# A change to a kernel

A Trainium2 kernel in Tile for eight cores. Each change is traced through the code before it is run; then its result is given, and at the end why.

## The inputs

From the reference program:

~~~python
D_MODEL = 2048
BATCH = 1
SEQ = 512
DEPTH = 1
D_MIX = D_MODEL
ROPE_THETA = 10000.0
RMS_EPS = 1e-6
NEG_INF = -1e30
TINY = 1e-30
Q_BLOCK = 128
WIDTH_A = D_MIX // 2
HEAD_DIM_A = 128
N_HEADS_A = WIDTH_A // HEAD_DIM_A
N_KV_A = 2
GROUP_A = N_HEADS_A // N_KV_A
KV_A = N_KV_A * HEAD_DIM_A
CMP_BLOCK = 32
CMP_STRIDE = 16
CMP_HIDDEN = 256
SEL_BLOCK = 64
SEL_TOPK = 16
SEL_Q_CHUNK = 32
WIN_A = 512
FORCE_SCORE = 1e4
WIDTH_B = D_MIX - WIDTH_A
HEAD_DIM_B = 64
N_HEADS_B = WIDTH_B // HEAD_DIM_B
N_KV_B = 2
GROUP_B = N_HEADS_B // N_KV_B
KV_B = N_KV_B * HEAD_DIM_B
WIN_B = 128
IN_SIZES = (WIDTH_A, KV_A, KV_A, KV_A, KV_A, KV_A, KV_A, WIDTH_A, 3 * N_HEADS_A,
            WIDTH_B, KV_B, KV_B, WIDTH_B)
D_IN = 2 * WIDTH_A + 6 * KV_A + 3 * N_HEADS_A + 2 * WIDTH_B + 2 * KV_B
kernel_name = 'nsa_swa_sink_hybrid_block'
_drawn_inputs = setup_float32
def setup_float32(seed: int = 0) -> dict:
    key = jax.random.key(0)
    ks = jax.random.split(key, 12)
    def nrm(k, shape, scale):
        return jax.random.normal(k, shape, jnp.float32) * scale
    flat_in = CMP_BLOCK * HEAD_DIM_A
    return {
        'x': nrm(ks[0], (BATCH, SEQ, D_MODEL), 1.0),
        'w_in': nrm(ks[1], (DEPTH, D_MODEL, D_IN), D_MODEL ** -0.5),
        'cmp_k_w1': nrm(ks[2], (DEPTH, flat_in, CMP_HIDDEN), flat_in ** -0.5),
        'cmp_k_w2': nrm(ks[3], (DEPTH, CMP_HIDDEN, HEAD_DIM_A), CMP_HIDDEN ** -0.5),
        'cmp_v_w1': nrm(ks[4], (DEPTH, flat_in, CMP_HIDDEN), flat_in ** -0.5),
        'cmp_v_w2': nrm(ks[5], (DEPTH, CMP_HIDDEN, HEAD_DIM_A), CMP_HIDDEN ** -0.5),
        'cmp_k_pos': nrm(ks[6], (DEPTH, CMP_BLOCK, HEAD_DIM_A), 0.1),
        'cmp_v_pos': nrm(ks[7], (DEPTH, CMP_BLOCK, HEAD_DIM_A), 0.1),
        'sinks': nrm(ks[8], (DEPTH, N_HEADS_B), 1.0),
        'w_out': nrm(ks[9], (DEPTH, D_MIX, D_MODEL), D_MIX ** -0.5),
        'norm_g': 1.0 + nrm(ks[10], (DEPTH, D_MODEL), 0.01),
        'final_g': 1.0 + nrm(ks[11], (D_MODEL,), 0.01),
    }
def setup_float32(seed=0):
    import zlib
    import numpy as np
    out = dict(_drawn_inputs(seed))
    spreads = {}
    factors = {'cmp_k_w1': 2.782,
     'cmp_k_w2': 2.803,
     'cmp_k_pos': 8.0,
     'cmp_v_pos': 12.824,
     'sinks': 36.586,
     'norm_g': 8.0,
     'final_g': 33.758}
    for name, (base, spread) in spreads.items():
        noise = np.random.default_rng([zlib.crc32(name.encode()), seed]).standard_normal(out[name].shape)
        drawn = base * np.exp(spread * noise) if base else spread * noise
        out[name] = __import__('jax').numpy.asarray(drawn.astype(out[name].dtype))
    for name, factor in factors.items():
        out[name] = (out[name] * factor).astype(out[name].dtype)
    return out
def setup_inputs():
    return {k: jnp.asarray(v).astype(jnp.bfloat16) for k, v in setup_float32(0).items()}
~~~

## The kernel

This version passes the check below.

~~~python
import contextlib
import numpy as np
import concourse.bass as bass
from concourse import mybir
from concourse.libnrt import PhysicalAddress, get_dma_mask_from_physical, logical_to_physical_core_id
bf = mybir.dt.bfloat16
fh = mybir.dt.float16
f32 = mybir.dt.float32
AF = mybir.ActivationFunctionType
OP = mybir.AluOpType
AX = mybir.AxisListType
RG = [list(range(8))]
NEG = -1e30
def input_shard_spec():
    a = ("core_a", "core_b", "hbm")
    return {
        "cmp_k_w1": (None, a, None),
        "cmp_v_w1": (None, a, None),
        "cmp_k_pos": (None, a, None),
        "cmp_v_pos": (None, a, None),
        "sinks": (None, ("core_a", "core_b")),
        "w_out": (None, None, a),
        "final_g": (a,),
    }
def _tables():
    import ml_dtypes
    tok = np.stack([np.r_[np.arange(0, 128), np.arange(384, 512)],
                    np.r_[np.arange(128, 256), np.arange(256, 384)]])
    inv128 = 10000.0 ** (-np.arange(0, 128, 2) / 128)
    inv64 = 10000.0 ** (-np.arange(0, 64, 2) / 64)
    a128 = np.concatenate([inv128, inv128])[:, None]
    a64 = np.concatenate([inv64] * 4)[:, None]
    tq = np.zeros((2, 128, 4, 256), np.float32)
    for th in range(2):
        t = tok[th][None, :]
        tq[th, :, 0] = np.cos(a128 * t)
        tq[th, :, 1] = np.sin(a128 * t) * np.where(np.arange(128) < 64, 1, -1)[:, None]
        tq[th, :, 2] = np.cos(a64 * t)
        tq[th, :, 3] = np.sin(a64 * t)
    ab = np.zeros((8, 128, 2), np.float32)
    ab[:, :, 0] = 1.0
    ab[2:4, :, 0] = 0.0
    ab[2:4, :, 1] = 1.0
    tkb = np.zeros((8, 128, 2, 2, 32), np.float32)
    tkb[:, :, 0] = 1.0
    for th in range(2):
        for s in range(2):
            t = tok[th][s * 128:(s + 1) * 128][:, None]
            tkb[6 + th, :, 0, s] = np.cos(t * inv64[None])
            tkb[6 + th, :, 1, s] = np.sin(t * inv64[None])
    q, k = np.arange(128)[:, None], np.arange(128)[None]
    tu = np.concatenate([np.where(k <= q, 0, NEG), np.where(k > q, 0, NEG)], 1)
    cm = np.zeros((2, 128, 66), np.float32)
    for th in range(2):
        for s in range(2):
            c = np.arange(32)[None]
            ok = (c * 16 + 31 <= tok[th][s * 128:(s + 1) * 128][:, None]) & (c < 31)
            cm[th, :, s * 32:(s + 1) * 32] = np.where(ok, 0, NEG)
            cm[th, :, 64 + s] = ok.any(1)
    p64 = np.zeros((128, 128), np.float32)
    for m in range(128):
        if m % 64 < 32:
            p64[m + 32, m] = -1
        else:
            p64[m - 32, m] = 1
    cb = p64.astype(np.float16)
    b16 = ml_dtypes.bfloat16
    return (tq.reshape(2, 128, 1024).astype(np.float16), ab, tkb.reshape(8, 128, 128).astype(np.float16), tu.astype(b16), cm.astype(b16), cb)
def kernel(tc, ins, outs):
    nc = tc.nc
    out = outs[0][0].rearrange("(n p) d -> n p d", p=128)
    x = ins["x"][0]
    w_in = ins["w_in"][0]
    tq_d, ab_d, tkb_d, tu_d, cm_d, cb_d = [nc.inline_tensor(a, name="ct%d" % n) for n, a in enumerate(_tables())]
    sp, pe, dve, act, pool = nc.sync, nc.tensor, nc.vector, nc.scalar, nc.gpsimd
    vpid = dve.partition_id()
    vg = vpid // 4
    vth = vpid % 2
    ppid = pe.partition_id()
    pth = ppid % 2
    qpid = pool.partition_id()
    qth = qpid % 2
    Dep, Cls, Rsn = mybir.DependencyInfo, mybir.DependencyClass, mybir.DependencyReason
    def nosync(a, b):
        return
    def after(a, b):
        tc.add_manual_dep(a.ins, b.ins.name, Dep(Cls.Sync, Rsn.DATA), reason="gate")
    ET = mybir.EngineType
    with tc.sbuf_pool(name="sb", bufs=1) as sb, tc.sbuf_pool(name="wk", bufs=2) as wk, \
            tc.psum_pool(name="ps", bufs=2) as ps, contextlib.ExitStack() as stack, \
            tc.manual_schedule(engines={ET.PE, ET.DVE, ET.Activation, ET.SP, ET.Pool}):
        def mm_bank(shape, dt=f32):
            return ps.tile(shape, dt, name="mm", tag="mm", bufs=2)
        def ss_bank(shape, dt=f32):
            return ps.tile(shape, dt, name="ss", tag="ss", bufs=2)
        def tt_bank():
            return ps.tile([128, 8, 128], fh, name="tt", tag="tt", bufs=2)
        def tt32_bank(shape):
            return ps.tile(shape, f32, name="tt32", tag="tt", bufs=2)
        cexp = sb.tile([128, 2], f32, name="cexp")
        dve.memset(cexp[:], -0.5)
        ep = sb.tile([128, 2, 8], f32, name="ep")
        dve.memset(ep[:], 1e-6 / 8)
        ep2 = sb.tile([128, 16], f32, name="ep2")
        dve.memset(ep2[:], 1e-6 / 16)
        junk = sb.tile([128, 8], f32, name="junk")
        idt = sb.tile([128, 128], fh, name="idt")
        pm = sb.tile([128, 128], fh, name="pm")
        idh, pm64 = idt[:], pm[:]
        act.activation(junk[:, 0:2], cexp[:], AF.Abs_reciprocal_sqrt)
        gr = sb.tile([16, 128], bf, name="gr")
        gr2 = sb.tile([8, 128], bf, name="gr2")
        pool.dma_start(out=gr[:], in_=ins["norm_g"][0].rearrange("(k p) -> k p", p=128))
        pool.memset(idh, 0.0)
        pool.affine_select(out=idh, in_=idh, compare_op=OP.not_equal, fill=1.0, base=0, pattern=[[-1, 128]], channel_multiplier=1)
        pool.dma_start(out=gr2[0:4], in_=ins["cmp_k_pos"][0])
        pool.dma_start(out=gr2[4:8], in_=ins["cmp_v_pos"][0])
        xt = sb.tile([128, 2, 2048], bf, name="xt", tag="xt", bufs=1)
        xrow = x.rearrange("(n p) d -> n p d", p=128)
        w4 = w_in.rearrange("(k p) n -> p k n", p=128)
        wkk = sb.tile([128, 16, 256], bf, name="wkk", tag="w", bufs=4)
        for arm in tc.SwitchCoreId([ET.SP], n=128):
            par = arm.logical % 2
            rk = arm.logical % 8
            ck = rk // 2 * 256 + rk // 6 * 256 + 1024
            for c in range(0, 2048, 512):
                sp.dma_start(out=xt[:, 0, c:c + 512], in_=xrow[par, :, c:c + 512])
            sp.dma_start(out=xt[:, 1, 0:1024], in_=xrow[3 - par, :, 0:1024])
            sp.dma_start(out=wkk[:, 0:4], in_=w4[:, 0:4, ck:ck + 256])
            sp.dma_start(out=xt[:, 1, 1024:2048], in_=xrow[3 - par, :, 1024:2048])
            for k in range(4, 16, 4):
                sp.dma_start(out=wkk[:, k:k + 4], in_=w4[:, k:k + 4, ck:ck + 256])
        pid = sp.partition_id()
        ci = pid // 2
        th = pid % 2
        def load_w(name, col, parts=1, gate=None, tag="w", bufs=4):
            t = sb.tile([128, 16, 256], bf, name=name, tag=tag, bufs=bufs)
            n = 16 // parts
            for q in range(parts):
                load_part(t, col, q * n, (q + 1) * n, gate if q == 0 else None)
            return t
        def load_part(t, col, k0, k1, gate):
            d = sp.dma_start(out=t[:, k0:k1], in_=w4[:, k0:k1, bass.ds(col, 256)])
            if gate is not None:
                after(d, gate)
        i2 = pid // 4
        i3 = pid // 6
        tq = sb.tile([128, 4, 256], fh, name="tq")
        tqv = tq_d.rearrange("v p f -> p v f")[:, bass.ds(th, 1), :].rearrange("p v (a b) -> p (v a) b", a=4)
        sp.dma_start(out=tq[:, 0:2], in_=tqv[:, 0:2])
        ab = sb.tile([128, 2], f32, name="ab")
        sp.dma_start(out=ab[:], in_=ab_d.rearrange("v p f -> p v f")[:, bass.ds(pid, 1), :].rearrange("p v f -> p (v f)"))
        cv = ci * 512 + i2 * 652 + i3 * 652 + 1792
        wv = load_w("wv", cv, 4)
        tkb = sb.tile([128, 2, 2, 32], fh, name="tkb")
        sp.dma_start(out=tkb[:], in_=tkb_d.rearrange("v p f -> p v f")[:, bass.ds(pid, 1), :].rearrange("p v (a b c) -> p (v a) b c", a=2, b=2))
        tu = sb.tile([128, 256], bf, name="tu")
        sp.dma_start(out=tu[:], in_=tu_d[:, :])
        wqa = load_w("wqa", ci * 256, 2)
        w1 = sb.tile([128, 2, 4, 256], bf, name="w1")
        vr = sb.tile([128, 8, 2, 128], fh, name="vr")
        kr = sb.tile([128, 8, 256], fh, name="kr")
        hr = sb.tile([128, 8, 128], fh, name="hr")
        yr = [sb.tile([128, 8, 256], bf, name="yr%d" % s) for s in range(2)]
        yb = [sb.tile([128, 8, 256], bf, name="yb%d" % s) for s in range(2)]
        er = [sb.tile([128, 8, 130], f32, name="er%d" % t) for t in range(4)]
        cc = stack.enter_context(tc.collective(replica_groups=RG, shared_outs=[t[:] for t in (kr, vr, hr, *yr, *yb, *er)], sems=11))
        nsem = iter(cc.sems)
        def exchange(dst_ap, src_ap, dst, a2a=False):
            sem = next(nsem)
            if a2a:
                n = cc.remote_dma_broadcast_einops(dst_ap, src_ap, remote_sem=sem, rearrange="R p S f -> S p R f")
            else:
                n = cc.remote_dma_broadcast_einops(dst_ap, src_ap, remote_sem=sem, repeat="R p f -> S p R f")
            cc.wait_inc(sem, n, acquire=[dst[:]])
        wz_ = sb.tile([128, 512], fh, name="wz_")
        dve.memset(wz_[:], 0)
        KB = sb.tile([128, 2, 4, 128], fh, name="KB")
        VB = sb.tile([128, 2, 2, 2, 128], fh, name="VB")
        Pc = sb.tile([128, 4, 128], fh, name="Pc")
        hsv = sb.tile([128, 2, 128], fh, name="hsv")
        KC = sb.tile([128, 2, 2, 33, 4], fh, name="KC")
        mkA = sb.tile([128, 8, 256], fh, name="mkA")
        mkB = sb.tile([128, 8, 256], fh, name="mkB")
        mk = sb.tile([128, 6, 128], bf, name="mk")
        mk1 = sb.tile([128, 4, 128], bf, name="mk1")
        mk0 = sb.tile([128, 3, 256], bf, name="mk0")
        pool.memset(mkA[:, :, 128:256], 0)
        ones = sb.tile([128, 128], fh, name="ones")
        dve.memset(ones[:], 16.0)
        wrm = ps.tile([128, 512], f32, name="oA", tag="oA", bufs=1)
        def warm(n):
            for _ in range(n):
                pe.matmul(wrm[:], wz_[:, 0:128], wz_[:], start=True, stop=True)
        pe.matmul(wrm[:, 0:128], wz_[:, 0:128], wz_[:, bass.ds(pth * 128, 128)], start=True, stop=True)
        warm(1)
        ssq = sb.tile([128, 2, 8], f32, name="ssq")
        rst = sb.tile([128, 2], f32, name="rst")
        hT = sb.tile([128, 16, 2, 128], fh, name="hT")
        hR = sb.tile([128, 16, 2, 128], fh, name="hR")
        rB = sb.tile([128, 2, 128], fh, name="rB")
        gf = sb.tile([128, 16], f32, name="gf")
        pg = ss_bank([128, 16])
        def jn():
            return wk.tile([128, 512], bf, name="jn", bufs=3)
        def msq(s):
            ms = mss[s] = wk.tile([128, 1], f32, name="ms")
            dve.scalar_tensor_tensor(junk[:, 0:8], ssq[:, s], 1.0 / 2048, ep[:, 0], OP.mult, OP.add, accum_out=ms[:])
        def rsq(s):
            act.activation(rst[:, s:s + 1], mss[s][:], AF.Abs_reciprocal_sqrt)
        mss = {}
        def diag(s, eng):
            dg = wk.tile([128, 128], fh, name="dg")
            eng.tensor_scalar(dg[:], idh, rst[:, s:s + 1], None, OP.mult)
            dgs.append(dg)
        dgs = []
        dve.tensor_copy(junk[:, 2:4], wz_[:, bass.ds(vpid // 6, 2)])
        dve.tensor_copy(junk[:, 2:4], wz_[:, bass.ds(vg + vpid % 4, 2)])
        pool.tensor_copy(junk[:, 4:6], wz_[:, bass.ds(qth, 2)])
        pR = ps.tile([128, 3, 128], f32, name="pR", tag="oB", bufs=1)
        def spread(s, eng):
            pe.matmul(pR[:, s], ones[:], dgs[s][:], start=True, stop=True)
            eng(rB[:, s], pR[:, s])
        def norm(s, q, eng):
            eng.tensor_tensor(hT[:, 4 * q:4 * q + 4, s], hR[:, 4 * q:4 * q + 4, s], rB[:, s:s + 1].to_broadcast([128, 4, 128]), OP.mult)
        def sqd(s, a, b, j):
            dve.scalar_tensor_tensor(jn()[:, 0:b - a], xt[:, s, a:b], 1.0, xt[:, s, a:b], OP.mult, OP.mult, accum_out=ssq[:, s, j:j + 1])
        def sqa(s, a, b, j):
            act.activation(jn()[:, 0:b - a], xt[:, s, a:b], AF.Square, accum_out=ssq[:, s, j:j + 1])
        dve.memset(ssq[:], 0)
        sqp = wk.tile([128, 2, 512], bf, name="tz", bufs=2)
        pT = {}
        def tgroup(s, q):
            p = pT[s, q] = ((ss_bank, mm_bank, tt32_bank, tt32_bank), (ss_bank, mm_bank, ss_bank, tt32_bank))[s][q]([128, 4, 128])
            for k in range(4):
                kk = q * 4 + k
                pe.matmul(p[:, k], xt[:, s, kk * 128:(kk + 1) * 128], idh, start=True, stop=True)
        def evac(s, q, on_dve, parts=1, mid=None):
            p = pT[s, q]
            if on_dve:
                n = 4 // parts
                for a in range(0, 4, n):
                    dve.tensor_tensor(hR[:, q * 4 + a:q * 4 + a + n, s], p[:, a:a + n], gf[:, q * 4 + a:q * 4 + a + n].unsqueeze(2).to_broadcast([128, n, 128]), OP.mult)
            else:
                for k in range(4):
                    kk = q * 4 + k
                    if k == 2 and mid:
                        mid()
                    act.activation(hR[:, kk, s], p[:, k], AF.Copy, scale=gf[:, kk:kk + 1])
        def kpart(k0, k1):
            for k in range(k0, k1):
                for c in range(2):
                    pe.matmul(pk[:, c], wkk[:, k, c * 128:(c + 1) * 128], hR[:, k].rearrange("p s t -> p (s t)"), start=False, stop=(k == 15 and c == 1))
        tgroup(0, 0)
        pe.matmul(pg[:], gr[:], idh[0:16, 0:16], start=True, stop=True)
        tgroup(0, 1)
        tgroup(0, 2)
        tgroup(0, 3)
        for q in range(4):
            sqd(0, q * 512, q * 512 + 256, 2 * q)
            sqa(0, q * 512 + 256, q * 512 + 512, 2 * q + 1)
            if q == 1:
                dve.tensor_scalar(gf[:], pg[:], 1.0 / 16, None, OP.mult)
        evac(0, 0, True, 2)
        msq(0)
        evac(0, 1, False, 1, lambda: rsq(0))
        for c in range(2):
            pool.tensor_tensor(sqp[:, c], xt[:, 1, c * 512:c * 512 + 512], xt[:, 1, c * 512:c * 512 + 512], OP.mult)
        tgroup(1, 0)
        tgroup(1, 1)
        evac(1, 0, True, 2)
        diag(0, dve)
        evac(0, 2, True)
        evac(1, 1, False)
        pk = ps.tile([128, 2, 256], f32, name="pk", tag="oA", bufs=1)
        for st in range(2):
            for k in range(4):
                for c in range(2):
                    pe.matmul(pk[:, c, st * 128:st * 128 + 128], wkk[:, k, c * 128:(c + 1) * 128], hR[:, k, st], start=(k == 0 and c == 0 and st == 0), stop=False)
        spread(0, act.copy)
        tgroup(1, 2)
        tgroup(1, 3)
        pe.matmul(pR[:, 2, 0:8], gr2[:], idh[0:8, 0:8], start=True, stop=True)
        evac(0, 3, False)
        evac(1, 2, True)
        evac(1, 3, True)
        for q in range(3):
            norm(0, q, pool)
        for c in range(2):
            dve.tensor_scalar(jn()[:], sqp[:, c], 1.0, 0.0, OP.mult, OP.add, accum_out=ssq[:, 1, c:c + 1])
        sqd(1, 1024, 1536, 2)
        sqa(1, 1536, 2048, 3)
        kpart(4, 8)
        kpart(8, 12)
        msq(1)
        rsq(1)
        norm(0, 3, dve)
        diag(1, dve)
        tk = sb.tile([128, 2, 256], fh, name="tk")
        dve.tensor_scalar(tk[:, 0], tq[:, 0], ab[:, 0:1], ab[:, 1:2], OP.mult, OP.add)
        dve.tensor_scalar(tk[:, 1], tq[:, 1], ab[:, 0:1], None, OP.mult)
        kpart(12, 14)
        spread(1, act.copy)
        kpart(14, 16)
        norm(1, 0, dve)
        norm(1, 3, pool)
        pool.memset(KB[:], 0)
        pool.memset(VB[:], 0)
        pool.memset(Pc[:], 0)
        pool.memset(hsv[:], 0)
        def masks():
            pool.memset(mk[:, 1], NEG)
            pool.memset(mk[:, 2], 0)
            pool.memset(mk1[:], 0)
            pool.tensor_copy(mk[:, 0], tu[:, 0:128])
            pool.tensor_copy(mk[:, 3], tu[:, 0:128])
            pool.tensor_copy(mk[:, 4], tu[:, 128:256])
            pool.tensor_copy(mk[:, 5], tu[:, 0:128])
            mkf = mk[:].rearrange("p a b -> p (a b)")
            pool.tensor_copy(mk1[:, 1], mkf[:, bass.ds(qth * 128, 128)])
            pool.tensor_copy(mk1[:, 3], mkf[:, bass.ds(qth * 128 + 256, 128)])
            pool.tensor_copy(mk0[:, 0], mkf[:, bass.ds(qth * 256, 256)])
            pool.tensor_copy(mk0[:, 1], mkf[:, bass.ds(qth * 512, 256)])
            pool.tensor_copy(mk0[:, 2], mkf[:, bass.ds(qth * 128 + 384, 256)])
        def unit_chunk(p, w, c, k0, k1, last=None):
            m = None
            for k in range(k0, k1):
                m = pe.matmul(p[:, c], w[:, k, c * 128:(c + 1) * 128], hT[:, k].rearrange("p s t -> p (s t)"), start=(k == 0), stop=(k == 15))
                if k == 0 and last is not None:
                    nosync(m, last)
            return m
        def unit(w):
            p = mm_bank([128, 2, 256])
            unit_chunk(p, w, 1, 0, 16, unit_chunk(p, w, 0, 0, 16))
            return p
        def rope_raw(p, scale):
            raw = wk.tile([128, 512], fh, name="raw")
            act.activation(raw[:], p[:].rearrange("p c t -> p (c t)"), AF.Copy, scale=scale)
            return raw
        def rope_mul(raw, cos, sin):
            rv = raw[:].rearrange("p (c t) -> p c t", c=2)
            t1 = wk.tile([128, 2, 256], fh, name="t1")
            t2 = wk.tile([128, 2, 256], fh, name="t2")
            dve.tensor_tensor(t1[:], rv, cos.unsqueeze(1).to_broadcast([128, 2, 256]), OP.mult)
            dve.tensor_tensor(t2[:], rv, sin.unsqueeze(1).to_broadcast([128, 2, 256]), OP.mult)
            return t1, t2
        def rope_dve(p, cos, sin, dst):
            raw = wk.tile([128, 512], fh, name="raw")
            rv = raw[:].rearrange("p (c t) -> p c t", c=2)
            dve.tensor_tensor(rv, p[:], rB[:].rearrange("p s t -> p (s t)").unsqueeze(1).to_broadcast([128, 2, 256]), OP.mult)
            norm(1, 1, dve)
            norm(1, 2, dve)
            t1 = wk.tile([128, 2, 256], fh, name="t1")
            t2 = wk.tile([128, 2, 256], fh, name="t2")
            dve.tensor_tensor(t1[:], rv, cos.unsqueeze(1).to_broadcast([128, 2, 256]), OP.mult)
            for a, b in ((0, 64), (64, 0)):
                dve.tensor_tensor(t2[a:a + 64], rv[b:b + 64], sin[b:b + 64].unsqueeze(1).to_broadcast([64, 2, 256]), OP.mult)
            return dve.tensor_tensor(dst[:], t1[:], t2[:], OP.add)
        def rope_rot(t, pm, dst):
            pr = ss_bank([128, 512])
            pe.matmul(pr[:], idh, t[0][:].rearrange("p c t -> p (c t)"), start=True, stop=False)
            pe.matmul(pr[:], pm, t[1][:].rearrange("p c t -> p (c t)"), start=False, stop=True)
            return act.copy(dst[:].rearrange("p c t -> p (c t)"), pr[:])
        mineV = sb.tile([128, 2, 4, 2, 128], fh, name="mineV")
        mineK = sb.tile([128, 2, 256], fh, name="mineK")
        rope_dve(pk, tk[:, 0], tk[:, 1], mineK)
        for d in range(2):
            gK = act.copy(mkA[:, 4 * d:4 * d + 4, 0:128].rearrange("p j (b l) -> p j b l", l=4), mineK[:].rearrange("p c t -> p (c t)").rearrange("p (b j l) -> p j b l", j=4, l=4))
        dve.tensor_copy(mkB[:].rearrange("p (g j) t -> p g j t", g=2), mineK[:].unsqueeze(2).to_broadcast([128, 2, 4, 256]))
        act.activation(junk[:, 0:2], ep[:, 0, 0:2], AF.Tanh)
        pv = mm_bank([128, 2, 256])
        def vpart(k0, k1):
            for s in range(2):
                for k in range(k0, k1):
                    pe.matmul(pv[:, s], hT[:, k, s], wv[:, k], start=(k == 0 and s == 0), stop=(k == 15 and s == 1))
        vpart(0, 8)
        vpart(8, 16)
        semK = next(nsem)
        for arm in tc.SwitchCoreId([ET.Pool], n=256):
            nK = cc.remote_dma_broadcast_einops(kr[:], (mkB if arm.logical % 8 > 3 else mkA)[:], remote_sem=semK, rearrange="R p S f -> S p R f")
        cc.wait_inc(semK, nK, acquire=[kr[:]])
        wqb = sb.tile([128, 16, 256], bf, name="wqb", tag="w", bufs=4)
        for q in range(4):
            load_part(wqb, ci * 256 + 3608, 4 * q, 4 * q + 4, gK if q == 1 else None)
        sp.dma_start(out=w1[:, 0], in_=ins["cmp_k_w1"][0].rearrange("(l d) h -> d l h", d=128))
        masks()
        pv4 = pv[:].rearrange("p s (b d) -> p s b d", d=64)
        pvc = pv[:, :, 0:128].rearrange("p s (c d) -> p s c d", d=32)
        mvf = mineV[:, :, 0].rearrange("p g s (a d) -> p s g a d", d=64)
        tc_ = sb.tile([128, 2, 4, 32], f32, name="tc_")
        ts_ = sb.tile([128, 2, 4, 32], f32, name="ts_")
        rb = sb.tile([128, 2, 6, 32], fh, name="rb")
        dve.tensor_tensor(tc_[:], pvc, tkb[:, 0].unsqueeze(2).to_broadcast([128, 2, 4, 32]), OP.mult)
        dve.tensor_tensor(ts_[:], pvc, tkb[:, 1].unsqueeze(2).to_broadcast([128, 2, 4, 32]), OP.mult)
        act.copy(mvf[:, :, 1, 1], pv4[:, :, 3])
        act.copy(rb[:, :, 4:6].rearrange("p s c d -> p s (c d)"), pv4[:, :, 2])
        vf = vpid // 6
        rbf = rb[:].rearrange("p s c d -> p s (c d)")
        dve.tensor_tensor(rb[:, :, 0:4:2], tc_[:, :, 0:4:2], ts_[:, :, 1:4:2], OP.subtract)
        dve.tensor_tensor(rb[:, :, 1:4:2], tc_[:, :, 1:4:2], ts_[:, :, 0:4:2], OP.add)
        act.copy(mvf[:, :, 0, 0], rb[:, :, 0:2].rearrange("p s c d -> p s (c d)"))
        dve.tensor_copy(mvf[:, :, 0, 1], rbf[:, :, bass.ds(vf * 64 + 64, 64)])
        dve.tensor_copy(mvf[:, :, 1, 0], rbf[:, :, bass.ds(128 - vf * 64, 64)])
        mv8 = mineV[:].rearrange("p g j s f -> p g j (s f)")
        gV = dve.tensor_copy(mv8[:, :, 1:4], mv8[:, :, 0:1].to_broadcast([128, 2, 3, 256]))
        exchange(vr[:].rearrange("p r s f -> p r (s f)"), mv8.rearrange("p g j f -> p (g j) f"), vr, True)
        d = sp.dma_start(out=w1[:, 1], in_=ins["cmp_v_w1"][0].rearrange("(l d) h -> d l h", d=128))
        after(d, gV)
        for t in range(4):
            pool.memset(er[t][:], 0)
        sp.dma_start(out=tq[:, 2:4], in_=tqv[:, 2:4])
        snk = sb.tile([128, 4], bf, name="snk")
        sp.dma_start(out=snk[:], in_=ins["sinks"][0:1, :].to_broadcast([128, 4]))
        krv = kr[:, :, 0:128].rearrange("p (i h) f -> p i h f", h=2)
        KCt = KC[:, :, :, 0:32].rearrange("p i g (t x) l -> p i g t (x l)", x=8)
        tsl = [slice(0, 4, 3), slice(1, 3)]
        mlr = sb.tile([128, 2, 4, 2, 32], fh, name="mlr")
        SA, SB = 128 ** -0.5, 0.125
        qa = sb.tile([128, 2, 256], fh, name="qa")
        def qa_head(c, p, k0, k1):
            for k in range(k0, k1):
                pe.matmul(p[:], wqa[:, k, c * 128:(c + 1) * 128], hT[:, k].rearrange("p s t -> p (s t)"), start=(k == 0), stop=(k == 15))
        def qa_raw(c, p):
            raw = wk.tile([128, 256], fh, name="qraw")
            act.activation(raw[:], p[:], AF.Copy, scale=SA)
            return raw
        def qa_rope(c, raw):
            t1 = wk.tile([128, 256], fh, name="qt1")
            t2 = wk.tile([128, 256], fh, name="qt2")
            dve.tensor_tensor(t1[:], raw[:], tq[:, 0], OP.mult)
            for a, b in ((0, 64), (64, 0)):
                dve.tensor_tensor(t2[a:a + 64], raw[b:b + 64], tq[b:b + 64, 1], OP.mult)
            dve.tensor_tensor(qa[:, c], t1[:], t2[:], OP.add)
        pq = [mm_bank([128, 256]), ss_bank([128, 256])]
        qa_head(0, pq[0], 0, 8)
        qa_head(1, pq[1], 0, 8)
        qa_head(0, pq[0], 8, 16)
        qr0 = qa_raw(0, pq[0])
        qa_head(1, pq[1], 8, 16)
        qr1 = qa_raw(1, pq[1])
        qa_rope(0, qr0)
        for kv in range(2):
            for h in range(2):
                dve.tensor_copy(KCt[:, kv, :, tsl[h]], krv[:, kv, h].rearrange("p (g s x) -> p g s x", g=2, s=2))
        qb = sb.tile([128, 2, 256], fh, name="qb")
        pqb = mm_bank([128, 2, 256])
        unit_chunk(pqb, wqb, 0, 0, 4)
        wza = load_w("wza", ci * 256 + 2560, 2)
        sp.dma_start(out=pm64, in_=cb_d[:, :])
        nm = sb.tile([128, 2, 2, 2], f32, name="nm")
        sums = sb.tile([128, 2, 2, 2], f32, name="sums")
        sc = sb.tile([128, 2, 2, 2], f32, name="sc")
        PA = [sb.tile([128, 2, 2, 256], fh, name="PA0"), sb.tile([128, 2, 2, 512], fh, name="PA1")]
        qsl = [slice(0, 128), slice(128, 256)]
        sp1 = {}
        def neg_masked(p, mask, init, acc):
            t = wk.tile([128, 512], f32, name="st", bufs=5)[:, 0:p.shape[-1]]
            dve.tensor_tensor_reduce(out=t, in0=p, in1=mask, scale=-1.0, scalar=init, op0=OP.add, op1=OP.min, accum_out=acc)
            return t
        def s1a(h, br):
            p = ss_bank([128, 4, 128])
            pe.matmul(p[:].rearrange("p (r s) x -> p r (s x)", r=2), qa[:, h, qsl[1]], kr[:, 4 + 2 * br:6 + 2 * br], start=True, stop=True)
            sp1[h, br] = neg_masked(p[:].rearrange("p a b -> p (a b)"), mk1[:].rearrange("p a b -> p (a b)"), 3e38, nm[:, 1, h, br:br + 1])
        def e1a(h, br):
            act.activation(PA[1][:, h, br], sp1[h, br], AF.Exp, bias=nm[:, 1, h, br:br + 1], scale=-1.0, accum_out=sums[:, 1, h, br:br + 1])
        def s0a(h, between=()):
            p = ss_bank([128, 2, 256])
            for br in range(2):
                pe.matmul(p[:, br].rearrange("p (r x) -> p r x", r=2), qa[:, h, qsl[0]], kr[:, 4 + 2 * br:6 + 2 * br, 0:128], start=True, stop=True)
            ts = []
            for br in range(2):
                ts.append(neg_masked(p[:, br], mk0[:, 0], 3e38, nm[:, 0, h, br:br + 1]))
                for f in between[br:br + 1]:
                    f()
            for br in range(2):
                act.activation(PA[0][:, h, br], ts[br], AF.Exp, bias=nm[:, 0, h, br:br + 1], scale=-1.0, accum_out=sums[:, 0, h, br:br + 1])
        PB = [sb.tile([128, 4, 256], fh, name="PB%d" % s) for s in range(2)]
        nmb = sb.tile([128, 2, 4], f32, name="nmb")
        smb = sb.tile([128, 2, 4], f32, name="smb")
        es = sb.tile([128, 2, 4], f32, name="es")
        KBf = KB[:].rearrange("p e a b -> p e (a b)")
        spb = {}
        def sB(s, pr_, between=()):
            pb = ss_bank([128, 2, 256])
            for e in range(2):
                hh = 2 * pr_ + e
                if s == 0:
                    pe.matmul(pb[:, e].rearrange("p (r x) -> p r x", r=2), qb[:, pr_, qsl[0]], KB[:, e, 0:4:2], start=True, stop=True)
                else:
                    pe.matmul(pb[:, e, 0:128], qb[:, pr_, qsl[1]], KBf[:, e, bass.ds(pth * 128 + 128, 128)], start=True, stop=True)
                    pe.matmul(pb[:, e, 128:256], qb[:, pr_, qsl[1]], KB[:, e, 3], start=True, stop=True)
            for e in range(2):
                hh = 2 * pr_ + e
                spb[s, hh] = neg_masked(pb[:, e], mk0[:, 1 + s], nsk[:, hh:hh + 1], nmb[:, s, hh:hh + 1])
                for f in between[e:e + 1]:
                    f()
        def eB(s, pr_):
            for e in range(2):
                hh = 2 * pr_ + e
                act.activation(PB[s][:, hh], spb[s, hh], AF.Exp, bias=nmb[:, s, hh:hh + 1], scale=-1.0, accum_out=smb[:, s, hh:hh + 1])
        def sB_sink(s):
            dve.tensor_tensor(es[:, s], nmb[:, s], nsk[:], OP.subtract)
            act.activation(es[:, s], es[:, s], AF.Exp)
        def p_mini_a(s, hs):
            todo = [lambda: dve.tensor_scalar(sc[:, s, hs], sums[:, s, hs], 1e-30, None, OP.max),
                    lambda: dve.reciprocal(sc[:, s, hs], sc[:, s, hs]),
                    lambda: dve.tensor_tensor(sc[:, s, hs], sc[:, s, hs], gth[:, s, hs, 1:3], OP.mult)]
            return todo
        def p_mul_a(s, hs, e):
            for h in range(hs.start, hs.stop):
                for br in range(2):
                    e.tensor_scalar(PA[s][:, h, br], PA[s][:, h, br], sc[:, s, h, br:br + 1], 1.0, OP.mult, OP.mult)
        def p_scale_a(s, hs, e=dve):
            for f in p_mini_a(s, hs):
                f()
            p_mul_a(s, hs, e)
        rb16 = sb.tile([128, 2, 4], fh, name="rb16")
        def b_inv(s):
            dve.scalar_tensor_tensor(smb[:, s], smb[:, s], 1e-30, es[:, s], OP.max, OP.add)
            with nc.allow_low_precision(reason="probabilities are fp16"):
                dve.reciprocal(rb16[:, s], smb[:, s])
            pool.tensor_copy(rbx[:, s], rb16[:, s].unsqueeze(2).to_broadcast([128, 4, 64]))
        rbx = sb.tile([128, 2, 4, 64], fh, name="rbx")
        Rp = {}
        def b_spread(s):
            Rp[s] = ss_bank([128, 2, 128])
            for pr_ in range(2):
                pe.matmul(Rp[s][:, pr_], rbx[:, s, 2 * pr_:2 * pr_ + 2].rearrange("p a b -> p (a b)"), idh, start=True, stop=True)
        def b_fold(s):
            dve.scalar_tensor_tensor(zs[s][:, 2:4], Rp[s][:], 0.5, zs[s][:, 2:4], OP.mult, OP.mult)
        PAT = [sb.tile([128, 8, 128], fh, name="PAT0"), sb.tile([128, 2, 8, 128], fh, name="PAT1")]
        PBT = [sb.tile([128, 8, 128], fh, name="PBT%d" % s) for s in range(2)]
        PcT = sb.tile([128, 4, 128], fh, name="PcT")
        def t1a(h, eng):
            pt = tt_bank()
            for br in range(2):
                for b in range(4):
                    pe.transpose(pt[:, br * 4 + b], PA[1][:, h, br, b * 128:(b + 1) * 128], idh)
            eng(PAT[1][:, h], pt[:])
        def t0a(eng):
            pt = tt_bank()
            for h in range(2):
                for br in range(2):
                    for b in range(2):
                        pe.transpose(pt[:, h * 4 + br * 2 + b], PA[0][:, h, br, b * 128:(b + 1) * 128], idh)
            eng(PAT[0][:], pt[:])
        def tB(s, eng):
            pt = tt_bank()
            for hh in range(4):
                for b in range(2):
                    pe.transpose(pt[:, hh * 2 + b], PB[s][:, hh, b * 128:(b + 1) * 128], idh)
            if eng is None:
                return pt
            eng(PBT[s][:], pt[:])
        o, ob = [None, None], [None, None]
        def pvA(s, h):
            prs = []
            for br in range(2):
                for b in range(4 if s else 2):
                    prs.append((vr[:, 2 * br + b // 2, b % 2] if s else vr[:, 2 * br + b, 0], PAT[1][:, h, br * 4 + b] if s else PAT[0][:, h * 4 + br * 2 + b]))
            prs.append((vc[:], PcT[:, s * 2 + h]))
            for j, (l, r) in enumerate(prs):
                pe.matmul(o[s][:, h], l, r, start=(j == 0), stop=(j == len(prs) - 1))
        def pvB(s, pr_):
            for j in range(4):
                pe.matmul(ob[s][:, 2 + pr_], VB[:, j // 2, s, j % 2], PBT[s][:, (2 * pr_ + j // 2) * 2 + j % 2], start=(j == 0), stop=(j == 3))
        pz = [None, None]
        zs = [sb.tile([128, 4, 128], bf, name="zs%d" % s) for s in range(2)]
        def zpair(s, k0):
            if k0 == 0:
                pz[s] = [mm_bank([128, 4, 128])] * 4
            for c in range(2):
                for k in range(k0, k0 + 8):
                    pe.matmul(pz[s][c][:, c], wza[:, k, c * 128:c * 128 + 128], hT[:, k, s], start=(k == 0 and c == 0), stop=(k == 15 and c == 1))
        def zc(s, c):
            if c == 0:
                pz[s] = [mm_bank([128, 4, 128])] * 4
            if s == 0 and c == 2:
                pz[s] = pz[s][:2] + [mm_bank([128, 4, 128])] * 2
            w = wza if c < 2 else wzb
            for k in range(16):
                pe.matmul(pz[s][c][:, c], w[:, k, (c % 2) * 128:(c % 2) * 128 + 128], hT[:, k, s], start=(k == 0), stop=(k == 15))
        tzs = {}
        def zmul(s, c0, c1):
            dve.scalar_tensor_tensor(zs[s][:, c0:c1], tzs[s][:, c0:c1], 1.0, pz[s][c0][:, c0:c1], OP.add, OP.mult)
        def zfin(s, c0, c1, mul=True):
            tz = tzs[s] = wk.tile([128, 4, 128], f32, name="tz", bufs=2)
            act.activation(tz[:, c0:c1], pz[s][c0][:, c0:c1], AF.Tanh, scale=0.5)
            if mul:
                zmul(s, c0, c1)
        y = [sb.tile([128, 4, 128], bf, name="y%d" % s) for s in range(2)]
        def ymul(s, c0, c1, dst):
            dve.tensor_tensor(y[s][:, c0:c1], (ob if c0 else o)[s][:, c0:c1], zs[s][:, c0:c1], OP.mult)
            exchange(dst[:], y[s][:, c0:c1].rearrange("p a b -> p (a b)"), dst)
        qa_rope(1, qr1)
        s1a(0, 0)
        e1a(0, 0)
        s1a(0, 1)
        e1a(0, 1)
        unit_chunk(pqb, wqb, 0, 4, 14)
        for kv in range(2):
            dve.tensor_copy(mlr[:, kv, :, :, 31], pR[:, 2, 4 * kv:4 * kv + 4].unsqueeze(2).to_broadcast([128, 4, 2]))
        for kv in range(2):
            for g in range(2):
                src = KC[:, kv, g, bass.ds(vg, 31)].rearrange("p c l -> p l c")
                dve.tensor_copy(mlr[:, kv, :, g, 0:31], src)
        gt = sb.tile([128, 2, 2, 3], f32, name="gt")
        vrf = vr[:].rearrange("p r s f -> p (r s f)")
        for s in range(2):
            dve.tensor_copy(gt[:, s].rearrange("p a b -> p (a b)"), vrf[:, bass.ds((vpid % 2) * 256 + ((vpid % 4) // 2) * 6 - vg * 116 + (1024 + 116 + s * 128), 6)])
        kbr = sb.tile([128, 4, 2, 64], fh, name="kbr")
        dve.tensor_copy(kbr[:], vr[:, 6:8].rearrange("p r s f -> p (r s) f")[:, :, 0:64].unsqueeze(2).to_broadcast([128, 4, 2, 64]))
        gth = sb.tile([128, 2, 2, 3], f32, name="gth")
        act.activation(gth[:], gt[:], AF.Tanh, scale=0.5)
        nsk = sb.tile([128, 4], f32, name="nsk")
        pool.tensor_scalar(nsk[:], snk[:], -1.0, None, OP.mult)
        pool.tensor_scalar(gth[:], gth[:], 1.0, 0.25, OP.add, OP.mult)
        s1a(1, 0)
        e1a(1, 0)
        unit_chunk(pqb, wqb, 0, 14, 16)
        unit_chunk(pqb, wqb, 1, 0, 4)
        s1a(1, 1)
        unit_chunk(pqb, wqb, 1, 4, 8)
        pkb = tt_bank()
        for t in range(4):
            pe.transpose(pkb[:, t], kbr[:, t].rearrange("p a b -> p (a b)"), idh)
        ph = ps.tile([128, 4, 64], f32, name="ph", tag="oB", bufs=1)
        for kv in range(2):
            for ht in range(2):
                for l in range(4):
                    pe.matmul(ph[:, kv * 2 + ht], w1[:, kv, l, ht * 128:(ht + 1) * 128], mlr[:, kv, l].rearrange("p a b -> p (a b)"), start=(l == 0), stop=(l == 3))
        mineH = sb.tile([128, 2, 4, 128], fh, name="mineH")
        for g in range(2):
            gH = act.copy(mineH[:, g].rearrange("p j (a b) -> p j a b", b=32), ph[:, :, g * 32:g * 32 + 32].unsqueeze(1).to_broadcast([128, 4, 4, 32]))
        exchange(hr[:], mineH[:].rearrange("p g j f -> p (g j) f"), hr, True)
        wzb = load_w("wzb", ci * 256 + 4888, 2, gate=gH, tag="xt", bufs=1)
        cm = sb.tile([128, 66], bf, name="cm")
        sp.dma_start(out=cm[:], in_=cm_d.rearrange("v p f -> p v f")[:, bass.ds(th, 1), :].rearrange("p v f -> p (v f)"))
        w2 = sb.tile([128, 2, 2, 128], bf, name="w2")
        for kv, n in enumerate(("cmp_k_w2", "cmp_v_w2")):
            sp.dma_start(out=w2[:, kv], in_=ins[n][0].rearrange("(t p) d -> p t d", p=128))
        wo = sb.tile([128, 16, 256], bf, name="wo", tag="w", bufs=4)
        sp.dma_start(out=wo[:], in_=ins["w_out"][0].rearrange("(k p) n -> p k n", p=128))
        xres = sb.tile([128, 4, 256], bf, name="xres")
        sp.dma_start(out=xres[:], in_=x.rearrange("(n p) d -> p n d", p=128)[:, :, bass.ds(pid * 256, 256)])
        fg = sb.tile([128, 256], bf, name="fg")
        sp.dma_start(out=fg[:], in_=ins["final_g"][None, :].to_broadcast([128, 256]))
        h4 = sb.tile([128, 6, 128], f32, name="h4")
        hsum = sb.tile([128, 4, 32], f32, name="hsum")
        hb = sb.tile([128, 4, 32], f32, name="hb")
        pool.tensor_tensor(h4[:, 0:4], hr[:, 0:4], hr[:, 4:8], OP.add)
        pool.tensor_tensor(h4[:, 4:6], h4[:, 0:2], h4[:, 2:4], OP.add)
        pool.tensor_tensor(hsum[:].rearrange("p a b -> p (a b)"), h4[:, 4], h4[:, 5], OP.add)
        pool.tensor_tensor(hb[:], hsum[:], hsum[:, :, 31:32].to_broadcast([128, 4, 32]), OP.add)
        p_scale_a(1, slice(0, 1))
        dve.tensor_copy(KB[64:128, 1], pkb[64:128, 0:4])
        unit_chunk(pqb, wqb, 1, 8, 16)
        e1a(1, 1)
        qraw = rope_raw(pqb, SB)
        s0a(0)
        rt = rope_mul(qraw, tq[:, 2], tq[:, 3])
        act.copy(KB[0:64, 0], pkb[0:64, 0:4])
        t1a(0, dve.tensor_copy)
        zpair(1, 0)
        rope_rot(rt, pm64, qb)
        mini = p_mini_a(1, slice(1, 2))
        mini[0]()
        s0a(1, mini[1:])
        p_mul_a(1, slice(1, 2), pool)
        zpair(1, 8)
        sB(1, 0)
        eB(1, 0)
        htn = sb.tile([128, 4, 32], f32, name="htn")
        act.activation(htn[:], hb[:], AF.Tanh, scale=0.5)
        hsk = sb.tile([128, 2, 32], fh, name="hsk")
        pool.tensor_scalar(htn[:], htn[:], 0.5, 0.5, OP.mult, OP.add)
        pool.tensor_tensor(hsk[:], htn[:, 0:2], hb[:, 0:2], OP.mult)
        pool.tensor_tensor(hsv[:, :, 0:31], htn[:, 2:4, 0:31], hb[:, 2:4, 0:31], OP.mult)
        pool.tensor_tensor(gth[:, :, :, 0], gth[:, :, :, 0], cm[:, 64:66].unsqueeze(2).to_broadcast([128, 2, 2]), OP.mult)
        mini = p_mini_a(0, slice(0, 2))
        mini[0]()
        sB(1, 1, mini[1:])
        p_mul_a(0, slice(0, 2), pool)
        zc(0, 0)
        eB(1, 1)
        sB(0, 0)
        sB_sink(1)
        eB(0, 0)
        t1a(1, dve.tensor_copy)
        for e in range(2):
            pool.tensor_copy(VB[:, e, 0, :, e * 64:e * 64 + 64], vr[:, 6:8, 0, 64:128])
            pool.tensor_copy(VB[:, e, 1, 0, e * 64:e * 64 + 64], vrf[:, bass.ds(qth * 128 + (6 * 256 + 128 + 64), 64)])
            pool.tensor_copy(VB[:, e, 1, 1, e * 64:e * 64 + 64], vr[:, 7, 1, 64:128])
        zc(1, 2)
        pkc = ps.tile([128, 160], f32, name="pkc", tag="oB", bufs=1)
        for ht in range(2):
            pe.matmul(pkc[:, 0:32], w2[:, 0, ht], hsk[:, ht], start=(ht == 0), stop=(ht == 1))
        for ht in range(2):
            pe.matmul(pkc[:, 32:160], hsv[:, ht], w2[:, 1, ht], start=(ht == 0), stop=(ht == 1))
        kvc = sb.tile([128, 160], fh, name="kvc")
        dve.tensor_copy(kvc[:], pkc[:])
        kc, vc = kvc[:, 0:32], kvc[:, 32:160]
        sB(0, 1)
        ptb = tB(1, None)
        pcs = ps.tile([128, 4, 32], f32, name="pcs", tag="oA", bufs=1)
        for s in range(2):
            for h in range(2):
                pe.matmul(pcs[:, s * 2 + h], qa[:, h, qsl[s]], kc[:], start=True, stop=False)
                pe.matmul(pcs[:, s * 2 + h], idh, cm[:, s * 32:s * 32 + 32], start=False, stop=True)
        nmc = sb.tile([128, 4], f32, name="nmc")
        smc = sb.tile([128, 4], f32, name="smc")
        dve.tensor_reduce(nmc[:], pcs[:], AX.X, OP.max, negate=True)
        for j in range(4):
            act.activation(Pc[:, j, 0:32], pcs[:, j], AF.Exp, bias=nmc[:, j:j + 1], accum_out=smc[:, j:j + 1])
        b_inv(1)
        sB_sink(0)
        dve.tensor_copy(PBT[1][:], ptb[:])
        dve.tensor_scalar(smc[:], smc[:], 1e-30, None, OP.max)
        dve.reciprocal(smc[:], smc[:])
        dve.tensor_tensor(smc[:], smc[:], gth[:, :, :, 0].rearrange("p a b -> p (a b)"), OP.mult)
        dve.tensor_tensor(Pc[:, :, 0:32], Pc[:, :, 0:32], smc[:].unsqueeze(2).to_broadcast([128, 4, 32]), OP.mult)
        zc(1, 3)
        zfin(1, 0, 4, False)
        eB(0, 1)
        t0a(act.copy)
        zc(0, 1)
        zmul(1, 0, 4)
        pt = tt_bank()
        for j in range(4):
            pe.transpose(pt[:, j], Pc[:, j], idh)
        dve.tensor_copy(PcT[:], pt[:, 0:4])
        b_spread(1)
        ob[1] = ps.tile([128, 4, 128], f32, name="ob1", tag="oB", bufs=1)
        o[1] = ps.tile([128, 4, 128], f32, name="o1", tag="oA", bufs=1)
        pvB(1, 0)
        pvB(1, 1)
        pvA(1, 0)
        pvA(1, 1)
        b_fold(1)
        ymul(1, 2, 4, yb[1])
        tB(0, act.copy)
        b_inv(0)
        ymul(1, 0, 2, yr[1])
        zc(0, 2)
        zfin(0, 0, 2)
        b_spread(0)
        o[0] = ps.tile([128, 4, 128], f32, name="o0", tag="oB", bufs=1)
        pvA(0, 0)
        pvA(0, 1)
        ymul(0, 0, 2, yr[0])
        zc(0, 3)
        ob[0] = ps.tile([128, 4, 128], f32, name="ob0", tag="oA", bufs=1)
        pvB(0, 0)
        pvB(0, 1)
        zfin(0, 2, 4)
        b_fold(0)
        ymul(0, 2, 4, yb[0])
        def fin_half(t, p, c):
            jk = wk.tile([128, 128], bf, name="jkh", bufs=2)
            act.activation(jk[:], p[:], AF.Square, accum_out=er[t][:, 0, 128 + c:129 + c])
            dve.tensor_tensor(er[t][:, 0, c * 64:c * 64 + 64].bitcast(bf), p[:], fg[:, c * 128:c * 128 + 128], OP.mult)
        def oproj_last(t, mid):
            for c in range(2):
                p = (mm_bank, ss_bank)[c]([128, 128])
                cs = slice(c * 128, c * 128 + 128)
                pe.matmul(p[:], idh, xres[:, t, cs], start=True, stop=False)
                for part in range(2):
                    for j in range(8):
                        q, i = j // 4, j % 4
                        pe.matmul(p[:], (yb if part else yr)[0][:, 2 * i + t, q * 128:q * 128 + 128], wo[:, part * 8 + 2 * i + q, cs],
                                  start=False, stop=(part == 1 and j == 7))
                if c:
                    mid()
                fin_half(t, p, c)
        def fin_mine(t, p, mid=None):
            rs = wk.tile([128, 256], f32, name="rs", bufs=2)
            dve.tensor_tensor(rs[:], p[:], xres[:, t], OP.add)
            jk = wk.tile([128, 256], bf, name="jk", bufs=2)
            act.activation(jk[:], rs[:], AF.Square, accum_out=er[t][:, 0, 128:129])
            if mid:
                mid()
            dve.tensor_tensor(er[t][:, 0, 0:128].bitcast(bf), rs[:], fg[:], OP.mult)
        def gather0(t):
            sem = next(nsem)
            for arm in tc.SwitchCoreId([ET.Pool], n=256):
                r, base = arm.logical % 8, arm.logical - arm.logical % 8
                par = arm.node_id_4 & 1
                phys = [logical_to_physical_core_id(base + q, par, trn_type="TRN2") for q in range(8)]
                masks = [get_dma_mask_from_physical(q, phys[0]) for q in phys]
                pa = PhysicalAddress.from_phys(phys[0], node_id=arm.node_id_4)
                if r:
                    cc.remote_dma(er[t][:, r], er[t][:, 0], remote_sem=sem, pid=pa.pnc, routing_id=pa.rid, dma_engine_mask=masks[r])
                else:
                    cc.wait_inc(sem, sum(bin(m).count("1") for m in masks[1:]), acquire=[er[t][:]])
        frs, obs, obw = {}, {}, {}
        def fin_a(t):
            fs = wk.tile([128, 1], f32, name="fs")
            jf = wk.tile([128, 8, 2], f32, name="jf")
            dve.scalar_tensor_tensor(jf[:], er[t][:, :, 128:130], 1.0 / 2048, ep2[:].rearrange("p (a b) -> p a b", b=2), OP.mult, OP.add, accum_out=fs[:])
            fr = frs[t] = sb.tile([128, 1], f32, name="fr%d" % t)
            act.activation(fr[:], fs[:], AF.Abs_reciprocal_sqrt)
        def fin_b(t, q, n):
            if t % 2 not in obw:
                obw[t % 2] = sb.tile([128, 2, 8, 256], bf, name="obw%d" % (t % 2), tag="w", bufs=4)
            ob = obs[t] = obw[t % 2][:, t // 2]
            dve.tensor_scalar(ob[:, q:q + n], er[t][:, q:q + n, 0:128].bitcast(bf), frs[t][:], None, OP.mult)
        def fin_c(t, cuts=(0, 4, 8)):
            for arm in tc.SwitchCoreId([ET.SP], n=256):
                if arm.logical % 8 == 0:
                    for a, b in zip(cuts, cuts[1:]):
                        sp.dma_start(out=out[t][:, a * 256:b * 256], in_=obs[t][:, a:b].rearrange("p r f -> p (r f)"))
        pt4 = {}
        def oproj(t, part):
            sl, th_ = (1, 0 if t == 3 else 1) if t > 1 else (0, t)
            first = part == (1 if sl else 0)
            if first:
                pt4[t] = (ss_bank, tt32_bank, mm_bank, ss_bank)[t]([128, 256])
            for j in range(8):
                c, i = j // 4, j % 4
                pe.matmul(pt4[t][:], (yb if part else yr)[sl][:, 2 * i + th_, c * 128:c * 128 + 128], wo[:, part * 8 + 2 * i + c],
                          start=(first and j == 0), stop=(not first and j == 7))
        act.activation(junk[:, 0:2], ep[:, 0, 0:2], AF.Abs_reciprocal_sqrt)
        oproj(3, 1)
        oproj(3, 0)
        fin_mine(3, pt4[3])
        gather0(3)
        oproj(2, 1)
        oproj(2, 0)
        fin_mine(2, pt4[2])
        gather0(2)
        oproj(0, 0)
        oproj(0, 1)
        fin_a(3)
        fin_b(3, 0, 4)
        fin_mine(0, pt4[0])
        gather0(0)
        fin_b(3, 4, 4)
        fin_c(3)
        fin_a(2)
        oproj_last(1, lambda: fin_b(2, 0, 4))
        gather0(1)
        fin_b(2, 4, 4)
        fin_c(2)
        fin_a(0)
        fin_b(0, 0, 4)
        fin_b(0, 4, 4)
        fin_c(0)
        fin_a(1)
        fin_b(1, 0, 2)
        fin_b(1, 2, 2)
        fin_b(1, 4, 4)
        fin_c(1, (0, 2, 4, 8))
~~~

## The check

Each version is built for the chip and then run in the instruction-level simulator with its race detector on. The run must end, and the outputs must be finite and agree with the reference within bounds. A version can fail by a data race, a semaphore race, a deadlock, NaN or inf, wrong values, a read of memory that it has not written, or a refusal by the build. The simulator fills memory that was never written with NaN and refuses most reads of bytes that still belong to an earlier tile. Tile gives a tile its slot at its first write; tiles of one tag take their slots in the order in which the code first writes them, while other ready work may be reordered; a deadlock over slots is found when the kernel is built. The race detector takes semaphore waits and drains, with what follows from them, as order. Queue order serves between TensorE's matmuls and transposes, except in the row-tile case below; on another engine it does not order a compute instruction's write after an earlier compute instruction's read, whatever the distance. It also counts as data races, when nothing orders them, two engines on one PSUM bank and 32-partition quadrant, reads included; two matmuls from different row tiles of one tiling mode into one bank and quadrant; and two Pool instructions in which different Q7 cores both read or both write the same 16 partitions, the cores being counted from each operand's start partition. A wait on an engine's compute instruction covers its earlier compute instructions. Most reads of SBUF or PSUM bytes last written under another tensor's name are refused, padding included.

## Change 1, to the kernel above

~~~diff
--- before.py
+++ after.py
@@ -201,6 +201,7 @@
         rB = sb.tile([128, 2, 128], fh, name="rB")
         gf = sb.tile([128, 16], f32, name="gf")
         pg = ss_bank([128, 16])
+        jna = sb.tile([128, 768], bf, name="jna", tag="y0", bufs=1)
         def jn():
             return wk.tile([128, 512], bf, name="jn", bufs=3)
         def msq(s):
@@ -229,6 +230,7 @@
             act.activation(jn()[:, 0:b - a], xt[:, s, a:b], AF.Square, accum_out=ssq[:, s, j:j + 1])
         dve.memset(ssq[:], 0)
         sqp = wk.tile([128, 2, 512], bf, name="tz", bufs=2)
+        sqp2 = wk.tile([128, 256], bf, name="tz", bufs=2)
         pT = {}
         def tgroup(s, q):
             p = pT[s, q] = ((ss_bank, mm_bank, tt32_bank, tt32_bank), (ss_bank, mm_bank, ss_bank, tt32_bank))[s][q]([128, 4, 128])
@@ -266,6 +268,7 @@
         evac(0, 1, False, 1, lambda: rsq(0))
         for c in range(2):
             pool.tensor_tensor(sqp[:, c], xt[:, 1, c * 512:c * 512 + 512], xt[:, 1, c * 512:c * 512 + 512], OP.mult)
+        pool.tensor_tensor(sqp2[:], xt[:, 1, 1024:1280], xt[:, 1, 1024:1280], OP.mult)
         tgroup(1, 0)
         tgroup(1, 1)
         evac(1, 0, True, 2)
@@ -288,8 +291,8 @@
             norm(0, q, pool)
         for c in range(2):
             dve.tensor_scalar(jn()[:], sqp[:, c], 1.0, 0.0, OP.mult, OP.add, accum_out=ssq[:, 1, c:c + 1])
-        sqd(1, 1024, 1536, 2)
-        sqa(1, 1536, 2048, 3)
+        dve.tensor_scalar(jn()[:, 0:256], sqp2[:], 1.0, 0.0, OP.mult, OP.add, accum_out=ssq[:, 1, 2:3])
+        act.activation(jna[:], xt[:, 1, 1280:2048], AF.Square, accum_out=ssq[:, 1, 3:4])
         kpart(4, 8)
         kpart(8, 12)
         msq(1)
@@ -299,15 +302,7 @@
         tk = sb.tile([128, 2, 256], fh, name="tk")
         dve.tensor_scalar(tk[:, 0], tq[:, 0], ab[:, 0:1], ab[:, 1:2], OP.mult, OP.add)
         dve.tensor_scalar(tk[:, 1], tq[:, 1], ab[:, 0:1], None, OP.mult)
-        kpart(12, 14)
-        spread(1, act.copy)
-        kpart(14, 16)
-        norm(1, 0, dve)
-        norm(1, 3, pool)
-        pool.memset(KB[:], 0)
-        pool.memset(VB[:], 0)
-        pool.memset(Pc[:], 0)
-        pool.memset(hsv[:], 0)
+        kpart(12, 16)
         def masks():
             pool.memset(mk[:, 1], NEG)
             pool.memset(mk[:, 2], 0)
@@ -363,18 +358,27 @@
             return act.copy(dst[:].rearrange("p c t -> p (c t)"), pr[:])
         mineV = sb.tile([128, 2, 4, 2, 128], fh, name="mineV")
         mineK = sb.tile([128, 2, 256], fh, name="mineK")
+        pv = mm_bank([128, 2, 256])
+        def vpart(s, k0, k1):
+            for k in range(k0, k1):
+                pe.matmul(pv[:, s], hT[:, k, s], wv[:, k], start=(k == 0 and s == 0), stop=(k == 15 and s == 1))
+        vpart(0, 0, 4)
+        spread(1, act.copy)
+        vpart(0, 4, 8)
+        norm(1, 0, dve)
+        norm(1, 3, pool)
+        pool.memset(KB[:], 0)
+        pool.memset(VB[:], 0)
+        pool.memset(Pc[:], 0)
+        pool.memset(hsv[:], 0)
+        vpart(1, 0, 8)
+        for s in range(2):
+            vpart(s, 8, 16)
         rope_dve(pk, tk[:, 0], tk[:, 1], mineK)
         for d in range(2):
             gK = act.copy(mkA[:, 4 * d:4 * d + 4, 0:128].rearrange("p j (b l) -> p j b l", l=4), mineK[:].rearrange("p c t -> p (c t)").rearrange("p (b j l) -> p j b l", j=4, l=4))
         dve.tensor_copy(mkB[:].rearrange("p (g j) t -> p g j t", g=2), mineK[:].unsqueeze(2).to_broadcast([128, 2, 4, 256]))
         act.activation(junk[:, 0:2], ep[:, 0, 0:2], AF.Tanh)
-        pv = mm_bank([128, 2, 256])
-        def vpart(k0, k1):
-            for s in range(2):
-                for k in range(k0, k1):
-                    pe.matmul(pv[:, s], hT[:, k, s], wv[:, k], start=(k == 0 and s == 0), stop=(k == 15 and s == 1))
-        vpart(0, 8)
-        vpart(8, 16)
         semK = next(nsem)
         for arm in tc.SwitchCoreId([ET.Pool], n=256):
             nK = cc.remote_dma_broadcast_einops(kr[:], (mkB if arm.logical % 8 > 3 else mkA)[:], remote_sem=semK, rearrange="R p S f -> S p R f")
@@ -588,7 +592,7 @@
             act.activation(tz[:, c0:c1], pz[s][c0][:, c0:c1], AF.Tanh, scale=0.5)
             if mul:
                 zmul(s, c0, c1)
-        y = [sb.tile([128, 4, 128], bf, name="y%d" % s) for s in range(2)]
+        y = [sb.tile([128, 4, 128], bf, name="y%d" % s, tag="y%d" % s, bufs=1) for s in range(2)]
         def ymul(s, c0, c1, dst):
             dve.tensor_tensor(y[s][:, c0:c1], (ob if c0 else o)[s][:, c0:c1], zs[s][:, c0:c1], OP.mult)
             exchange(dst[:], y[s][:, c0:c1].rearrange("p a b -> p (a b)"), dst)
~~~

### Trace

1. The hunks, in order.
 - Hunk 1 adds `jna`, [128,768] bf16, tag "y0", bufs=1 in `sb`.
 - Hunk 2 adds `sqp2`, [128,256] bf16, named "tz" in `wk`, bufs=2.
 - Hunk 3 adds a Pool square of `xt[:, 1, 1024:1280]` into `sqp2`.
 - Hunk 4 replaces `sqd(1, 1024, 1536, 2)` and `sqa(1, 1536, 2048, 3)` by a DVE sum of `sqp2` into `ssq` column 2 and an Act square of 1280:2048 into column 3.
 - Hunk 5 merges `kpart(12, 14)` and `kpart(14, 16)`, and removes `spread(1)`, `norm(1, 0)`, `norm(1, 3)` and four Pool memsets from that place.
 - Hunk 6 puts `pv`, a new `vpart(s, k0, k1)`, and the removed lines before `rope_dve(...)`, and drops the old `vpart` calls after it.
 - Hunk 7 gives `y` the tags "y0" and "y1".

2. `jna` and `y[0]` share a slot. `jna` holds 768*2 = 1536 bytes and `y[0]` 4*128*2 = 1024, so the slot grows by 512 bytes. Does `y[0]` disturb a live `jna`? The only use of `jna` is as the unread main output of one Act square. `y[0]` is first written by `ymul(0, 0, 2, yr[0])`, far later, and Tile orders that write after the release of `jna`. `exchange` reads only `y[s][:, c0:c1]`, which the same `ymul` has just written, so no bytes under the name `jna` are read. This place is sound.

3. The "tz" tag. First writes go `sqp` (slot 0), `sqp2` (slot 1), then `tz` of `zfin(1, 0, 4, False)`, `zfin(0, 0, 2)` and `zfin(0, 2, 4)`. The largest is 2048 bytes, as before, with two slots already reserved. The third tile needs `sqp` released, whose last readers are the two DVE sums before `msq(1)`. The fourth needs `sqp2` released, whose reader is the DVE sum in hunk 4. Each `zmul` reads only the columns its own Tanh wrote: 0:4, 0:2, 2:4. No cycle arises.

4. The sum of squares for s=1. Columns 0 and 1 take 0:512 and 512:1024; column 2 takes 1024:1280; column 3 takes 1280:2048. Together these are 2048 elements, each once. Columns 4 to 7 come from `dve.memset(ssq[:], 0)`. `jn()[:, 0:256]` matches `sqp2[:]` in shape. The Pool operands are SBUF on both sides, which the engine may reach. The value is right.

5. `pv` and the "mm" banks. Before `pv` the tag holds `tgroup(0, 1)` and `tgroup(1, 1)`; `pv` stays third, with `pq[0]` fourth, so the slot order is unchanged. The third tile waits for the Act evacuation `evac(0, 1, False, ...)`, issued earlier. In the accumulation, `start` is set only at k=0, s=0, which clears the whole bank's bits; s=1 columns are then overwritten at k=0 and accumulated later, and s=0 is not cleared again. By the Trainium skill's PSUM page, that is the permitted idiom for disjoint columns in one bank. The last matmul of the sequence is s=1, k=15, with `stop`.

6. Who writes `hT` before each `vpart` read? The only writer is `norm`, which fills `hT[:, 4*q:4*q+4, s]`.
 For s=0: `norm(0, q, pool)` for q = 0, 1, 2 and `norm(0, 3, dve)` all stand earlier. `vpart(0, 0, 4)` and `vpart(0, 4, 8)` read k = 0..7, which are covered, and `vpart(0, 8, 16)` reads k = 8..15, covered also.
 For s=1: the moved lines give `norm(1, 0, dve)`, k = 0..3, and `norm(1, 3, pool)`, k = 12..15. Where are q = 1 and q = 2? They stand in the body of `rope_dve`: `norm(1, 1, dve)` and `norm(1, 2, dve)`, right after the product with `rB`. The diff does not alter that function.

7. Running the new order by hand for s=1. After the Pool memsets comes `vpart(1, 0, 8)`:
 - k=0: reads `hT[:, 0, 1]`, written by `norm(1, 0)`.
 - k=3: reads `hT[:, 3, 1]`, written.
 - k=4: reads `hT[:, 4, 1]`, whose writer is `norm(1, 1)`.
 - k=7: the same.
 Then `vpart(1, 8, 16)` reads k=8..11, whose writer is `norm(1, 2)`, and k=12..15, written by `norm(1, 3)`.
 Only after this loop comes `rope_dve(pk, tk[:, 0], tk[:, 1], mineK)`. In the old text `rope_dve` stood before both `vpart` calls, so the dependencies ran from the norms to the matmuls. Now the reads are traced first.

8. Could Tile turn the order round? Dependencies come from access history in code order: a read followed by a later write of the same bytes is a write-after-read, so `norm(1, 1)` is made to wait for the matmuls rather than the reverse. The body also runs under `tc.manual_schedule` with PE and DVE listed. Nothing makes the k=4 matmul wait for a value not yet produced. This is ordered, so it is not a race, and there is no cycle: `vpart` waits on `norm(1, 0)`, `norm(1, 3)` and `wv` only, all earlier.

9. Does `hT` hold older bytes at k=4..11, s=1? It is `sb.tile([128, 16, 2, 128], fh, name="hT")`, with no shared tag, and no memset of it appears. These 8*128 columns per partition are never written before the read. The simulator fills such memory with NaN, so the products put NaN in `pv[:, 1]`, from where `mineV`, `vr` and the output would inherit it if the run went on.

10. The remaining moves. `spread(1, act.copy)` still precedes `norm(1, 0)`, so `rB[:, 1]` is written before `rope_dve` reads it. `KB`, `VB`, `Pc` and `hsv` are zeroed before their later partial writes. `kpart(12, 16)` reads only `hR` and `wkk`, and still ends with `stop` at k=15, c=1. None of these adds a fault.

11. Weighing. The tag sharing, the sums and the bank order hold. The premature read of `hT[:, 4:12, 1]` is certain on every schedule, and comes before anything downstream. Its cause is a read of never-written memory; NaN is its consequence. The forecast is a failure by that read, with NaN as the nearest other label.

Verdict before the run: it reads memory that it has not written, or goes out of bounds (chance of passing: 3 in 100).

### Result

The version read memory that it had not written, or went out of bounds.

~~~text
concourse.bass_interp.WorkerFailure: Worker process crashed during simulation: 1 (exit code 1), 2 (exit code 1), 3 (exit code 1), 4 (exit code 1), 5 (exit code 1), 6 (exit code 1), 7 (exit code 1), 8 (exit code 1)
Worker 1 raised RuntimeError: Attempt to read data for sbuf tensor hT_1466 (id: 48) accessed memory that's uninitialized
(The other workers' errors are in this exception's `raised`, and on stderr.)
~~~

## Trying a fix

Steps 7 and 9 found this fault. The message's tensor hT_1466 is the tile `hT`; the uninitialized bytes are its s=1 columns k=4 to 11. Its id 48 and the worker numbers 1 to 8, all eight cores, point to no other place.

~~~diff
--- before.py
+++ after.py
@@ -344,6 +344,4 @@
             rv = raw[:].rearrange("p (c t) -> p c t", c=2)
             dve.tensor_tensor(rv, p[:], rB[:].rearrange("p s t -> p (s t)").unsqueeze(1).to_broadcast([128, 2, 256]), OP.mult)
-            norm(1, 1, dve)
-            norm(1, 2, dve)
             t1 = wk.tile([128, 2, 256], fh, name="t1")
             t2 = wk.tile([128, 2, 256], fh, name="t2")
@@ -367,4 +365,6 @@
         vpart(0, 4, 8)
         norm(1, 0, dve)
+        norm(1, 1, dve)
+        norm(1, 2, dve)
         norm(1, 3, pool)
         pool.memset(KB[:], 0)
~~~

All four s=1 groups of `hT` are now written before `vpart(1, 0, 8)`, so its matmuls wait for the norms. The moved products need only `hR` and `rB[:, 1]`, both written earlier, and `rope_dve` has one caller. No tile, bank or byte is added. The risk left is a second fault in the shared "y0" or "tz" slots or in the sums, which steps 2 to 5 found sound. Chance of passing: 93 in 100.

The patched version passed the check.

The run confirms the cure: both norms now precede the s=1 reads, a needed dependency and no surplus one. The patched version was not run on a chip. In DVE program order the `rB` product in `rope_dve` now follows the two norms instead of preceding them; the early `pv`, `jna` and `sqp2` stay. Moving the k=4 to 15 matmuls of s=1 behind the `rope_dve` call, so that the one with `stop` stays last, is another place to mend, untested.

## Why change 1 failed

The deciding rule is Tile's: dependencies follow code order, so a write placed after a read waits for that read and cannot supply it. Before the change both `vpart` calls stood after `rope_dve`, whose body wrote the missing quarters.

A chip would not be spared (not run): the matmuls would take whatever those SBUF bytes hold, so `pv[:, 1]`, then `mineV` and `vr`, could be wrong, with no error promised.

The trace in hindsight. The forecast was right. Steps 6 and 7 decided it, by listing the writer of each quarter of `hT` for s=1 and finding where q = 1 and q = 2 stood; step 8 closed the escape that scheduling might restore the order, and step 9 excluded older bytes. Recounted: 8 k values times 128 columns are unwritten, as step 9 says; the `ssq` parts 512, 512, 256 and 768 make 2048; `jna` is 1536 bytes against 1024 for `y[0]`.

One detail of step 8 is false: `vpart` does not wait on `norm(1, 0)`, `norm(1, 3)` and `wv` only. For s=0 it also waits on the four `norm(0, q, ...)`, as step 6 implies, and for its bank on the evacuation that step 5 names. All of these stand earlier in the code, so the conclusion that there is no cycle holds.

The result settles that the read is refused at once, so NaN never reaches an output. The patched version keeps `jna`, `sqp2` and the early `pv`, and its pass agrees with steps 2 to 5.

To carry over. When matmuls are moved ahead of a helper call, read the helper's body for writes unrelated to its name, and check for every index of the moved reads that its writer stands earlier in the code.
